# A change to a kernel

A Trainium2 kernel in Tile for eight cores. Each change is traced through the code before it is run; then its result is given, and at the end why.

## The inputs

From the reference program:

~~~python
D_MODEL = 1024
BATCH = 1
SEQ = 1024
DEPTH = 2
N_MIXERS = 2
NORM_EPS = 1e-5
DILATED_GROUPS = ((128, 1), (512, 4), (2048, 16))
N_GROUPS = len(DILATED_GROUPS)
ATTN_HEADS = 8
HEAD_DIM = D_MODEL // ATTN_HEADS
ATTN_WIDTH = ATTN_HEADS * HEAD_DIM
ATTN_IN = N_GROUPS * 3 * ATTN_WIDTH
ATTN_BLOCK = 128
ROPE_THETA = 10000.0
GLA_HEADS = 4
GLA_KEY_DIM = D_MODEL // 2
GLA_VAL_DIM = D_MODEL
GLA_DK = GLA_KEY_DIM // GLA_HEADS
GLA_DV = GLA_VAL_DIM // GLA_HEADS
GLA_GATE_RANK = 16
GLA_GATE_NORMALIZER = 16.0
GLA_CHUNK = 64
GLA_IN = 2 * GLA_KEY_DIM + 2 * GLA_VAL_DIM + GLA_GATE_RANK
D_FF = 4 * D_MODEL
kernel_name = "hybrid_dilated_attn_gla_sqrelu"
_drawn_inputs = setup_float32
def setup_float32(seed: int = 0) -> dict:
    key = jax.random.key(0)
    ks = jax.random.split(key, 16)
    n_attn = (DEPTH + 1) // N_MIXERS
    n_gla = DEPTH // N_MIXERS
    def w(k, shape, fan_in):
        return jax.random.normal(k, shape, jnp.float32) * (fan_in ** -0.5)
    def gain(k, shape):
        return 1.0 + 0.02 * jax.random.normal(k, shape, jnp.float32)
    return {
        "x": jax.random.normal(ks[0], (BATCH, SEQ, D_MODEL), jnp.float32),
        "norm_mix_w": gain(ks[1], (DEPTH, D_MODEL)),
        "norm_mlp_w": gain(ks[2], (DEPTH, D_MODEL)),
        "final_norm_w": gain(ks[3], (D_MODEL,)),
        "attn_w_in": w(ks[4], (n_attn, D_MODEL, ATTN_IN), D_MODEL),
        "attn_w_out": w(ks[5], (n_attn, ATTN_WIDTH, D_MODEL), ATTN_WIDTH),
        "gla_w_in": w(ks[6], (n_gla, D_MODEL, GLA_IN), D_MODEL),
        "gla_w_gate_up": w(ks[7], (n_gla, GLA_GATE_RANK, GLA_KEY_DIM), GLA_GATE_RANK),
        "gla_b_gate": 0.02 * jax.random.normal(ks[8], (n_gla, GLA_KEY_DIM), jnp.float32),
        "gla_norm_w": gain(ks[9], (n_gla, GLA_DV)),
        "gla_w_out": w(ks[10], (n_gla, GLA_VAL_DIM, D_MODEL), GLA_VAL_DIM),
        "mlp_w_up": w(ks[11], (DEPTH, D_MODEL, D_FF), D_MODEL),
        "mlp_w_down": w(ks[12], (DEPTH, D_FF, D_MODEL), D_FF),
    }
def setup_float32(seed=0):
    import zlib
    import numpy as np
    out = dict(_drawn_inputs(seed))
    spreads = {}
    factors = {'norm_mix_w': 2.924,
     'final_norm_w': 9.054,
     'gla_b_gate': 8.0,
     'gla_norm_w': 20.291,
     'norm_mlp_w': 2.728}
    for name, (base, spread) in spreads.items():
        noise = np.random.default_rng([zlib.crc32(name.encode()), seed]).standard_normal(out[name].shape)
        drawn = base * np.exp(spread * noise) if base else spread * noise
        out[name] = __import__('jax').numpy.asarray(drawn.astype(out[name].dtype))
    for name, factor in factors.items():
        out[name] = (out[name] * factor).astype(out[name].dtype)
    return out
def setup_inputs():
    return {k: jnp.asarray(v).astype(jnp.bfloat16) for k, v in setup_float32(0).items()}
~~~

## The kernel

This version passes the check below. Parts that the changes do not touch are left out, as marked.

~~~python
import numpy as np
import ml_dtypes
import concourse.bass as bass
from concourse import mybir
from concourse.libnrt import CoreAddress, get_dma_mask_from_physical
from concourse.replica_groups import logical_to_physical_core_id
BF = mybir.dt.bfloat16
F32 = mybir.dt.float32
F16 = mybir.dt.float16
U16 = mybir.dt.uint16
ACTF = mybir.ActivationFunctionType
ALU = mybir.AluOpType
AX = mybir.AxisListType
NEG = -1e30
EPS = 1e-5
NCORES = 8
def input_shard_spec():
    return {}
def _const_table():
    p = np.arange(128)[:, None]
    f = np.arange(128)[None, :]
    cols = {}
    parts = []
    off = 0
    def put(name, a):
        nonlocal off
        cols[name] = (off, a.shape[1])
        parts.append(a.astype(np.float32))
        off += a.shape[1]
    put("ones", np.ones((128, 128)))
    put("mneg", np.full((128, 128), -1.0 / 128))
    cur = np.where(f <= p, 0.0, NEG)
    prev = np.where(f >= p, 0.0, NEG)
    dead = np.full((128, 128), NEG)
    put("mq", np.concatenate([dead, cur, prev, cur, prev, cur], 1))
    same = (p % 2 == f % 2)
    put("mq2", np.where(same & (f <= p), 0.0, NEG))
    curT = np.where(p <= f, 0.0, NEG)
    prevT = np.where(p >= f, 0.0, NEG)
    put("mt", np.concatenate([curT, prevT, curT, prevT], 1))
    put("mt2", np.where(same & (p <= f), 0.0, NEG))
    pos = np.arange(1024, dtype=np.float32)
    inv = (np.float32(10000.0) ** (-np.arange(0, 128, 2, dtype=np.float32) / 128)).astype(np.float32)
    ang = pos[None, :] * inv[:, None]
    cos, sin = np.cos(ang), np.sin(ang)
    rope = np.concatenate([(p == f).astype(np.float32), np.concatenate([cos, cos], 0), np.concatenate([sin, -sin], 0)], 1).astype(np.float16)
    g = 1.0 / 16
    mbh = np.where((f >= 64) & (p >= 64) & (p <= f), g, 0.0) - np.where((f < 64) & (p > f) & (p < 64), g, 0.0)
    put("mbh", mbh)
    put("mend", np.where(p > f, g, 0.0))
    put("mcol", np.concatenate([np.where(p[:, :1] < 64, g, 0.0), np.full((128, 1), g)], 1))
    put("tri", np.where(p <= f, 1.0, 0.0))
    table = np.concatenate(parts, 1).astype(ml_dtypes.bfloat16)
    return table, cols, rope
def win(ap, dims, off=0):
    return bass.AP(tensor=ap.tensor, offset=ap.offset + off, ap=[list(ap.ap[0])] + [list(d) for d in dims])
def kernel(tc, ins, outs):
    nc = tc.nc
    PE, V, A, G, S = nc.tensor, nc.vector, nc.scalar, nc.gpsimd, nc.sync
    pid = nc.partition_id()
    table_np, cols, rope_np = _const_table()
    table = nc.inline_tensor(table_np, name="ctab")
    rtab = nc.inline_tensor(rope_np, name="ropetab")
    W = table_np.shape[1]
    x_d = ins["x"][0]
    out_d = outs[0][0]
    win_d = ins["attn_w_in"][0].rearrange("(k p) (c h d) -> p k c h d", p=128, c=9, h=8)
    A.preload_act_table_set("natural_log_exp_and_others")
    from contextlib import ExitStack
    with ExitStack() as st:
        const = st.enter_context(tc.sbuf_pool(name="const", bufs=1))
        ring = st.enter_context(tc.sbuf_pool(name="ring", bufs=13))
        glb = st.enter_context(tc.sbuf_pool(name="glb", bufs=1))
        acc = st.enter_context(tc.psum_pool(name="acc", bufs=4))
        wk = st.enter_context(tc.psum_pool(name="wk", bufs=4))
        def bank(pool=wk, dt=F32, name="bk"):
            return pool.tile([128, 512 if dt == F32 else 1024], dt, name=name, tag=pool.name if hasattr(pool, "name") else "b")
        def accb(dt=F32):
            return acc.tile([128, 512 if dt == F32 else 1024], dt, name="accb", tag="accb")
        def wkb(dt=F32):
            return wk.tile([128, 512 if dt == F32 else 1024], dt, name="wkb", tag="wkb")
        ct = const.tile([128, W], BF, name="ct")
        def C(name, a=0, b=None):
            o, n = cols[name]
            return ct[:, o + a:o + (n if b is None else b)]
        ct16 = const.tile([128, 128 + 2048], F16, name="ct16")
        ident16, cos_t, sin_t = ct16[:, 0:128], ct16[:, 128:1152], ct16[:, 1152:2176]
        identb = const.tile([128, 128], BF, name="identb")
        ident = identb[:]
        dmas = []
        gated = []
        sent = [None]
        GATED = 29
        pieces = []
        def slot(shape, dt=BF):
            return ring.tile(shape, dt, name="wp", tag="wp")
        def after(late_, first, why):
            tc.add_manual_dep(late_.ins, first.ins.name, mybir.DependencyInfo(mybir.DependencyClass.Sync, mybir.DependencyReason.DATA), reason=why)
        def stream(src, shape):
            t = slot(shape)
            d = S.dma_start(out=t[:], in_=src)
            if len(dmas) >= 2:
                after(d, dmas[-2], "few loads in flight")
            dmas.append(d)
            if len(dmas) == GATED + 1:
                gated.append(d)
            return t
        plan = []
        def rows_piece(w, i):
            return w.rearrange("(q k p) n -> q p k n", k=4, p=128)[i], [128, 4, 1024]
        def cols_piece(w, a):
            return w.rearrange("(k p) n -> p k n", p=128)[:, :, a:a + 512], [128, 8, 512]
# ... lines 113 to 128 left out
        def load_next():
            nonlocal plan_pos
            nm, i, src, shape = plan[plan_pos]
            got[nm, i] = stream(src, shape)
            plan_pos += 1
        attn_stack = ExitStack()
        ap_ = attn_stack.enter_context(tc.sbuf_pool(name="attn", bufs=1))
        rot = attn_stack.enter_context(tc.sbuf_pool(name="rot", bufs=3))
        xs = [slot([128, 4, 1024]) for _ in range(2)]
        xt = [xs[i // 4][:, i % 4, :] for i in range(8)]
        ws = [slot([128, 4, 8, 128]) for _ in range(2)]
        hslots = [slot([128, 4, 1024], F16) for _ in range(2)]
        order = [(2, 0), (2, 1), (1, 0), (1, 1), (0, 0), (0, 1), (2, 2), (1, 2), (0, 2)]
        wq = {gc: (ws[i // 4][:, i % 4, :, :] if i < 8 else ap_.tile([128, 8, 128], BF, name="wlast")[:]) for i, gc in enumerate(order)}
        nrow = const.tile([128, 128], BF, name="nrow")
        V.memset(nrow[:], 0.0)
        def load_x(i):
            S.dma_start(out=xt[i], in_=x_d[i * 128:(i + 1) * 128, :])
        def load_w(i):
            g, c = order[i]
            S.dma_start(out=wq[g, c], in_=win_d[:, :, g * 3 + c, bass.ds(pid, 1), :].rearrange("p k o d -> p k (o d)"))
        load_x(0)
        A.dma_start(out=ident16, in_=rtab[:, 0:128])
        A.dma_start(out=nrow[0:16, :], in_=ins["norm_mix_w"][:, :].rearrange("l (k p) -> (l k) p", p=128))
        A.dma_start(out=nrow[16:32, :], in_=ins["norm_mlp_w"][:, :].rearrange("l (k p) -> (l k) p", p=128))
        for i in range(1, 4):
            load_x(i)
        load_w(0)
        for i in range(4, 6):
            load_x(i)
        load_w(1)
        for i in range(6, 8):
            load_x(i)
        S.dma_start(out=ct16[:, 128:2176], in_=rtab[:, 128:2176])
        load_w(2)
        S.dma_start(out=ct[:], in_=table[:, :])
        for i in range(3, 9):
            load_w(i)
        V.tensor_copy(identb[:], ident16)
        xo = glb.tile([128, 1024], BF, name="xo")
        S.dma_start(out=xo[:], in_=x_d[bass.ds(pid * 128, 128), :])
        wlr = const.tile([128, 8, 128], BF, name="wlr")
        G.memset(wlr[:], 0.0)
        S.dma_start(out=wlr[:, :, 0:16], in_=ins["gla_w_in"][0].rearrange("(k p) n -> p k n", p=128)[:, :, 3072:3088])
        wup = const.tile([128, 512], BF, name="wup")
        G.memset(wup[:], 0.0)
        S.dma_start(out=wup[0:16, :], in_=ins["gla_w_gate_up"][0])
        bgb = const.tile([128, 512], BF, name="bgb")
        S.dma_start(out=bgb[:], in_=ins["gla_b_gate"][0:1, :].broadcast_to([128, 512]))
        gnb = const.tile([128, 256], BF, name="gnb")
        S.dma_start(out=gnb[:], in_=ins["gla_norm_w"][0:1, :].broadcast_to([128, 256]))
        fnb = const.tile([128, 1024], BF, name="fnb")
        S.dma_start(out=fnb[:], in_=ins["final_norm_w"][:].unsqueeze(0).broadcast_to([128, 1024]))
        ncol_ps = wkb(BF)
        PE.transpose(ncol_ps[:, 0:128], nrow[:], ident)
        ncol = const.tile([128, 32], BF, name="ncol")
        V.tensor_copy(ncol[:], ncol_ps[:, 0:32])
        epst = const.tile([128, 1], F32, name="epst")
        V.memset(epst[:], EPS)
        def rsqrt(out, ss, n):
            A.activation(out, ss, ACTF.Ln, scale=1.0 / n, bias=epst[:])
            A.activation(out, out, ACTF.Exp, scale=-0.5)
        ss0 = rot.tile([128, 8], F32, name="ss0", bufs=1)
        r0 = rot.tile([128, 8], F32, name="r0", bufs=1)
        xns, tps = {}, {}
        def squares(i):
            sq = rot.tile([128, 1024], BF, name="sq", bufs=1)
            A.activation(sq[:], xt[i], ACTF.Square, accum_out=ss0[:, i:i + 1])
        def roots(i):
            rsqrt(r0[:, i:i + 2], ss0[:, i:i + 2], 1024)
        def scale(i):
            xns[i] = rot.tile([128, 1024], F16, name="xn", bufs=4)
            (G if i % 2 else V).tensor_scalar(xns[i][:], xt[i], r0[:, i:i + 1], None, ALU.mult)
        def flip(i):
            tps[i] = wkb(F16)
            for k in range(8):
                PE.transpose(tps[i][:, k * 128:(k + 1) * 128], xns[i][:, k * 128:(k + 1) * 128], ident16)
        def place(i):
            for q in range(2):
                V.tensor_tensor(hslots[q][:, :, i * 128:(i + 1) * 128], tps[i][:, 512 * q:512 * q + 512].rearrange("p (k t) -> p k t", k=4),
                                ncol[:, 4 * q:4 * q + 4].unsqueeze(2).broadcast_to([128, 4, 128]), ALU.mult)
        hT = [hslots[k // 4][:, k % 4, :] for k in range(8)]
        qk = {}
        vt = {}
        def project_qk(g, c):
            t = ap_.tile([128, 1024], F16, name=f"qk{g}{c}")
            qk[g, c] = t
            for n in range(2):
                if g == 2:
                    ps = early[c, n]
                else:
                    ps = wkb()
                    for k in range(8):
                        PE.matmul(ps[:], wq[g, c][:, k, :], hT[k][:, n * 512:(n + 1) * 512], start=k == 0, stop=k == 7)
                raw = rot.tile([128, 512], F16, name="raw")
                A.copy(raw[:], ps[:])
                sl = slice(n * 512, (n + 1) * 512)
                tt = rot.tile([128, 512], F16, name="tt")
                V.tensor_tensor(tt[:], raw[:], cos_t[:, sl], ALU.mult)
                uu = rot.tile([128, 512], F16, name="uu")
                V.tensor_tensor(uu[0:64, :], raw[64:128, :], sin_t[64:128, sl], ALU.mult)
                V.tensor_tensor(uu[64:128, :], raw[0:64, :], sin_t[0:64, sl], ALU.mult)
                V.tensor_tensor(t[:, sl], tt[:], uu[:], ALU.add)
        def tok_ap(base, g, t):
            if g == 0:
                return base[:, t * 128:(t + 1) * 128]
            if g == 1:
                r, n = divmod(t, 2)
                return win(base, [[4, 128]], r + 512 * n)
            return win(base, [[8, 128]], t)
        def project_v(g):
            t = ap_.tile([128, 8, 128], F16, name=f"v{g}")
            vt[g] = t
            for h in range(2):
                ps = wkb()
                for j in range(4):
                    for k in range(8):
                        PE.matmul(ps[:, j * 128:(j + 1) * 128], tok_ap(hT[k], g, h * 4 + j), wq[g, 2][:, k, :],
                                  start=k == 0, stop=k == 7, skip_group_check=True)
                A.copy(t[:, h * 4:(h + 1) * 4, :].rearrange("p a b -> p (a b)"), ps[:])
        mcol = ap_.tile([128, 24], BF, name="mcol")
        def pass1(g):
            q, k_ = qk[g, 0][:], qk[g, 1][:]
            for b in range(2 if g == 2 else 4):
                ps = accb()
                if g == 2:
                    PE.matmul(ps[:], ident, C("mq2").unsqueeze(1).broadcast_to([128, 4, 128]), start=True, stop=False, skip_group_check=True)
                    for j in range(4):
                        t = 4 * b + j
                        PE.matmul(ps[:, j * 128:(j + 1) * 128], tok_ap(q, 2, t), tok_ap(k_, 2, t), start=False, stop=j == 3, skip_group_check=True)
                    V.tensor_reduce(mcol[:, 16 + 4 * b:20 + 4 * b], ps[:].rearrange("p (a f) -> p a f", a=4), AX.X, ALU.max)
                    continue
                first = g == 1 or b == 0
                PE.matmul(ps[:], ident, C("mq", 0, 512) if first else C("mq", 256, 768), start=True, stop=False, skip_group_check=True)
                for j in range(2):
                    t = 2 * b + j
                    lone = first and j == 0
                    qa = tok_ap(q, g, t)
                    if lone:
                        ka, oa = tok_ap(k_, g, t), ps[:, 128:256]
                    elif g == 0:
                        ka, oa = k_[:, (t - 1) * 128:(t + 1) * 128], ps[:, j * 256:(j + 1) * 256]
                    else:
                        ka, oa = win(k_, [[4, 256]], b), ps[:, 256:512]
                    PE.matmul(oa, qa, ka, start=False, stop=j == 1, skip_group_check=True)
                V.tensor_reduce(mcol[:, 8 * g + 2 * b:8 * g + 2 * b + 2], ps[:].rearrange("p (a f) -> p a f", a=2), AX.X, ALU.max)
        early = {}
        def early_proj(c, n, h):
            if h == 0:
                early[c, n] = accb()
            for k in range(8):
                PE.matmul(early[c, n][:, h * 256:(h + 1) * 256], wq[2, c][:, k, :], hT[k][:, n * 512 + h * 256:n * 512 + (h + 1) * 256],
                          start=h == 0 and k == 0, stop=h == 1 and k == 7, skip_group_check=True)
        ET = mybir.EngineType
        with tc.manual_schedule(engines={ET.PE, ET.DVE, ET.Activation}):
            for i in range(0, 8, 2):
                squares(i)
                squares(i + 1)
                roots(i)
                scale(i)
                scale(i + 1)
                flip(i)
                flip(i + 1)
                place(i)
                place(i + 1)
                if i >= 2:
                    for c in range(2):
                        early_proj(c, (i - 2) // 4, (i // 2 - 1) % 2)
            for c in range(2):
                early_proj(c, 1, 1)
        for i in range(9):
            load_next()
        for c in range(2):
            project_qk(2, c)
        pass1(2)
        for g in (1, 0):
            project_qk(g, 0)
            project_qk(g, 1)
            pass1(g)
        for g in (2, 1, 0):
            project_v(g)
        for i in range(4):
            load_next()
        mrow = ap_.tile([128, 1024], BF, name="mrow")
        for n in range(2):
            bs = []
            for g in range(3):
                ps = wkb()
                bs.append(ps)
                if g == 0:
                    for j in range(4):
                        t = 4 * n + j
                        PE.matmul(ps[:, j * 128:(j + 1) * 128], mcol[:, t:t + 1].broadcast_to([128, 128]), ident, start=j == 0, stop=j == 3, skip_group_check=True)
                elif g == 1:
                    for r in range(4):
                        PE.matmul(win(ps[:], [[4, 128]], r), mcol[:, 8 + 2 * r + n:9 + 2 * r + n].broadcast_to([128, 128]), ident, start=r == 0, stop=r == 3, skip_group_check=True)
# ... lines 325 to 328 left out
            m01 = rot.tile([128, 512], F32, name="m01", bufs=2)
# ... lines 330 to 332 left out
        SC = float(128 ** -0.5)
        num = [accb(), accb()]
        den = [accb(), accb()]
        started = [False, False]
        mr = mrow[:]
        def pv(half, out_dims, out_off, vg, pt, last=False):
            s = not started[half]
            started[half] = True
            PE.matmul(win(num[half][:], out_dims, out_off), vg, pt, start=s, stop=last, skip_group_check=True)
            PE.matmul(win(den[half][:], out_dims, out_off), C("ones"), pt, start=s, stop=last, skip_group_check=True)
        def expo(ps, n, nm):
            pt = rot.tile([128, 512], F16, name="pt")
            A.activation(pt[:, 0:n], ps[:, 0:n], ACTF.Exp, scale=SC)
            return pt
        mm = C("mneg")
        q, k_ = qk[2, 0][:], qk[2, 1][:]
        for b in range(2):
            ps = wkb()
            PE.matmul(ps[:], ident, C("mt2").unsqueeze(1).broadcast_to([128, 4, 128]), start=True, stop=False, skip_group_check=True)
            PE.matmul(ps[:], mm, win(mr, [[1, 4], [8, 128]], 4 * b), start=False, stop=False, skip_group_check=True)
            for j in range(4):
                t = 4 * b + j
                PE.matmul(ps[:, j * 128:(j + 1) * 128], tok_ap(k_, 2, t), tok_ap(q, 2, t), start=False, stop=j == 3, skip_group_check=True)
            pt = expo(ps, 512, f"p2{b}")
            for j in range(4):
                t = 4 * b + j
                for h in range(2):
                    pv(h, [[8, 64]], t, vt[2][:, t, :], pt[:, 128 * j + 64 * h:128 * j + 64 * h + 64])
        q, k_ = qk[1, 0][:], qk[1, 1][:]
        for r in range(4):
            ps = wkb()
            PE.matmul(ps[:, 0:384], ident, C("mt", 0, 384), start=True, stop=False, skip_group_check=True)
            PE.matmul(ps[:, 0:256], mm, win(mr, [[4, 256]], r), start=False, stop=False, skip_group_check=True)
            PE.matmul(ps[:, 256:384], mm, win(mr, [[4, 128]], r + 512), start=False, stop=False, skip_group_check=True)
            PE.matmul(ps[:, 0:256], tok_ap(k_, 1, 2 * r), win(q, [[4, 256]], r), start=False, stop=False, skip_group_check=True)
            PE.matmul(ps[:, 256:384], tok_ap(k_, 1, 2 * r + 1), win(q, [[4, 128]], r + 512), start=False, stop=True, skip_group_check=True)
            pt = expo(ps, 384, f"p1{r}")
            pv(0, [[4, 128]], r, vt[1][:, 2 * r, :], pt[:, 0:128])
            pv(1, [[4, 128]], r, vt[1][:, 2 * r, :], pt[:, 128:256])
            pv(1, [[4, 128]], r, vt[1][:, 2 * r + 1, :], pt[:, 256:384])
        oT = ap_.tile([128, 1024], F16, name="oT")
        def finish(h):
            ld = rot.tile([128, 512], F32, name="ld")
            A.activation(ld[:], den[h][:], ACTF.Ln)
            A.activation(ld[:], ld[:], ACTF.Exp, scale=-1.0)
            V.tensor_tensor(oT[:, h * 512:(h + 1) * 512], num[h][:], ld[:], ALU.mult)
        q, k_ = qk[0, 0][:], qk[0, 1][:]
        for b in range(4):
            ps = wkb()
            w2 = 512 if b < 3 else 384
            PE.matmul(ps[:, 0:w2], ident, C("mt", 0, w2), start=True, stop=False, skip_group_check=True)
            if b < 3:
                PE.matmul(ps[:], mm, win(mr, [[128, 2], [1, 256]], 256 * b), start=False, stop=False, skip_group_check=True)
            else:
                PE.matmul(ps[:, 0:256], mm, mr[:, 768:1024], start=False, stop=False, skip_group_check=True)
                PE.matmul(ps[:, 256:384], mm, mr[:, 896:1024], start=False, stop=False, skip_group_check=True)
            for j in range(2):
                t = 2 * b + j
                wd = 256 if t < 7 else 128
                PE.matmul(ps[:, j * 256:j * 256 + wd], tok_ap(k_, 0, t), q[:, t * 128:t * 128 + wd], start=False, stop=j == 1, skip_group_check=True)
            pt = expo(ps, w2, f"p0{b}")
            for j in range(2):
                t = 2 * b + j
                o = j * 256
                v_ = vt[0][:, t, :]
                if t == 7:
                    pv(1, [[1, 128]], 384, v_, pt[:, o:o + 128], last=True)
                elif t == 3:
                    pv(0, [[1, 128]], 384, v_, pt[:, o:o + 128], last=True)
                    pv(1, [[1, 128]], 0, v_, pt[:, o + 128:o + 256])
                else:
                    pv(t // 4, [[1, 256]], (t % 4) * 128, v_, pt[:, o:o + 256])
            if b == 1:
                finish(0)
        finish(1)
        oall = glb.tile([128, 8, 128], F16, name="oall")
        with tc.collective(replica_groups=[list(range(8))], shared_outs=[oall[:]], sems=1) as cc:
            inc = cc.remote_dma_broadcast_einops(oall[:], oT[:].rearrange("p (s t) -> p s t", s=8), remote_sem=cc.sems[0], rearrange="R p S f -> S p R f")
            cc.wait_inc(cc.sems[0], inc, acquire=[oall[:]])
        attn_stack.close()
        late = st.enter_context(tc.sbuf_pool(name="late", bufs=1, reuse_waits="tile"))
        def piece(nm, i):
            while (nm, i) not in got:
                load_next()
            return got[nm, i]
        def half(a, n):
            return a[:, n * 512:(n + 1) * 512]
        def transposed(xb, wcol, nm):
            t = late.tile([128, 8, 128], BF, name=nm, tag="hTl", bufs=2)
            tp = wkb(BF)
            for k in range(8):
                PE.transpose(tp[:, k * 128:(k + 1) * 128], xb[:, k * 128:(k + 1) * 128], ident)
            for n in range(2):
                src = tp[:, n * 512:(n + 1) * 512].rearrange("p (k t) -> p k t", k=4)
                if wcol is None:
                    V.tensor_copy(t[:, 4 * n:4 * n + 4, :], src)
                else:
                    V.tensor_tensor(t[:, 4 * n:4 * n + 4, :], src, wcol[:, 4 * n:4 * n + 4].unsqueeze(2).broadcast_to([128, 4, 128]), ALU.mult)
            return t
        def row_rstd(xs, nm):
            sq = late.tile([128, 1024], BF, name="sqj", tag="sqj")
            ss = late.tile([128, 2], F32, name=nm + "ss")
            for n in range(2):
                A.activation(half(sq, n), half(xs, n), ACTF.Square, accum_out=ss[:, n:n + 1])
            sm = late.tile([128, 1], F32, name=nm + "sm")
            V.tensor_tensor(sm[:], ss[:, 0:1], ss[:, 1:2], ALU.add)
            r = late.tile([128, 1], F32, name=nm)
            rsqrt(r[:], sm[:], 1024)
            return r
        def residual(ys, scal, xprev, nm):
            xb = late.tile([128, 1024], BF, name=nm + "b", tag="xb")
            xf = late.tile([128, 1024], F32, name=nm + "f", tag="xf", bufs=2)
            for dst in (xb, xf):
                for n in range(2):
                    if scal is None:
                        V.tensor_tensor(half(dst, n), ys[n][:], half(xprev, n), ALU.add)
                    else:
                        V.scalar_tensor_tensor(half(dst, n), ys[n][:], scal[:], half(xprev, n), ALU.mult, ALU.add)
            return xb, xf
        def mlp(l, xb, xf, wcol):
            r = row_rstd(xb, f"mr{l}")
            r2 = late.tile([128, 1], F32, name=f"mr2{l}")
# ... lines 455 to 457 left out
            aT = late.tile([128, 32, 128], BF, name=f"aT{l}", tag="aT")
            def down(i, ns=(0, 1)):
                w = piece(f"dn{l}", i)
                for kk in range(4):
                    kf = 4 * i + kk
                    for n in ns:
                        PE.matmul(ys[n][:], aT[:, kf, :], w[:, kk, n * 512:(n + 1) * 512], start=kf == 0, stop=kf == 31)
            for i in range(8):
# ... lines 466 to 470 left out
                z = rel.tile([128, 512], F32, name="z")
# ... lines 472 to 480 left out
            return residual(ys, r2, xf, f"mx{l}")
        rel = st.enter_context(tc.sbuf_pool(name="rel", bufs=2, reuse_waits="tile"))
        ys = [accb(), accb()]
        for h in range(8):
# ... lines 485 to 494 left out
        lrT = late.tile([128, 128], BF, name="lrT")
# ... lines 496 to 498 left out
        z = late.tile([128, 512], F32, name="zg", tag="zg")
        V.scalar_tensor_tensor(z[:], gk_ps[:], gr[:], bgb[:], ALU.mult, ALU.add)
        za = late.tile([128, 512], F32, name="za", tag="za")
# ... lines 502 to 504 left out
        ls = late.tile([128, 512], F16, name="ls")
        V.scalar_tensor_tensor(ls[:], z[:], 0.0, za[:], ALU.min, ALU.subtract)
        def proj(nm, a):
            w = piece(nm, a)
            ps = wkb()
            for k in range(8):
                PE.matmul(ps[:], gT[:, k, :], w[:, k, :], start=k == 0, stop=k == 7)
            return ps
        ET_ = {ET.DVE, ET.Activation}
        with tc.manual_schedule(engines=ET_):
# ... lines 515 to 517 left out
            ebe = late.tile([128, 512], F32, name="ebe")
# ... lines 519 to 522 left out
            ecol = late.tile([128, 4, 2], F32, name="ecol")
            A.activation(ecol[:], col_ps[:, 0:8].rearrange("p (h c) -> p h c", c=2), ACTF.Exp)
            kC = late.tile([128, 512], BF, name="kC")
            V.scalar_tensor_tensor(kC[:], k_ps[:], gr[:], ebe[:], ALU.mult, ALU.mult)
            umine = glb.tile([128, 8, 130], BF, name="umine")
# ... lines 528 to 531 left out
            v = late.tile([128, 1024], F16, name="gv")
# ... lines 533 to 541 left out
            uin = late.tile([128, 8, 130], BF, name="uin")
# ... lines 543 to 547 left out
            eb = late.tile([128, 512], F32, name="eb")
            A.activation(eb[:], bh_ps[:], ACTF.Exp)
            enb = late.tile([128, 512], F32, name="enb")
            A.activation(enb[:], bh_ps[:], ACTF.Exp, scale=-1.0)
            kh = late.tile([128, 512], BF, name="kh")
            V.scalar_tensor_tensor(kh[:], k_ps[:], gr[:], enb[:], ALU.mult, ALU.mult)
            grq = late.tile([128, 1], F32, name="grq")
            V.tensor_scalar(grq[:], gr[:], SC, None, ALU.mult)
            q_ps = proj("q", 0)
            qh = late.tile([128, 512], BF, name="qh")
# ... lines 558 to 563 left out
            khT = late.tile([128, 512], BF, name="khT")
            V.tensor_copy(khT[:], tp[:, 0:512])
            qhT = late.tile([128, 512], BF, name="qhT")
            A.copy(qhT[:], tp[:, 512:1024])
            dsum = late.tile([128, 8], F32, name="dsum")
            V.tensor_tensor(dsum[:], uin[:, :, 128], uin[:, :, 129], ALU.add)
            sout = glb.tile([128, 8, 128], BF, name="sout")
            V.memset(sout[:, 0, :], 0.0)
            sfull = late.tile([128, 6, 128], F32, name="sfull")
# ... lines 573 to 576 left out
            sin = late.tile([128, 1024], BF, name="sin")
            with tc.collective(replica_groups=[list(range(8))], shared_outs=[sin[:]], sems=1) as cc:
                inc = cc.remote_dma_broadcast_einops(sin[:].rearrange("p (r f) -> p r f", r=8), sout[:], remote_sem=cc.sems[0], rearrange="R p S f -> S p R f")
                cc.wait_inc(cc.sems[0], inc, acquire=[sin[:]])
            qw = late.tile([128, 512], BF, name="qw")
            for h in range(4):
# ... lines 583 to 586 left out
            aTm = late.tile([128, 4, 128], BF, name="aTm")
# ... lines 588 to 592 left out
            gate = late.tile([128, 1024], BF, name="gate")
            for n in range(2):
                ps = proj("g", 2048 + 512 * n)
                zz = late.tile([128, 512], F32, name="zz", tag="zg")
                V.tensor_scalar(zz[:], ps[:], gr[:], -80.0, ALU.mult, ALU.max)
                sg = late.tile([128, 512], F32, name="sg", tag="za")
# ... lines 599 to 606 left out
        og = late.tile([128, 1024], BF, name="og")
        for n in range(2):
            sso = late.tile([128, 2], F32, name=f"sso{n}")
            for j in range(2):
                sj = rel.tile([128, 256], BF, name="sj")
                A.activation(sj[:], o_ps[n][:, j * 256:(j + 1) * 256], ACTF.Square, accum_out=sso[:, j:j + 1])
            ro = late.tile([128, 2], F32, name=f"ro{n}")
# ... lines 614 to 627 left out
        NP = 4
        CW = 1024 // NP
        fin = late.tile([128, NP, 7, CW], BF, name="fin")
# ... lines 631 to 633 left out
        x4 = late.tile([128, 1024], F32, name="x4", tag="xf", bufs=2)
        x4w = [late.tile([128, 512], F32, name="x4w", tag=t) for t in ("zg", "za")]
        ss = late.tile([128, 2], F32, name="frss")
        for n in range(2):
            V.scalar_tensor_tensor(half(x4, n), ys[n][:], r2[:], half(x3f, n), ALU.mult, ALU.add)
            sq = late.tile([128, 512], BF, name="sqf", tag="sqj")
            A.activation(sq[:], half(x4, n), ACTF.Square, accum_out=ss[:, n:n + 1])
            V.tensor_tensor(x4w[n][:], half(x4, n), half(fnb, n), ALU.mult)
        sm = late.tile([128, 1], F32, name="frsm")
        V.tensor_tensor(sm[:], ss[:, 0:1], ss[:, 1:2], ALU.add)
        fr = late.tile([128, 1], F32, name="fr")
        rsqrt(fr[:], sm[:], 1024)
        mine = glb.tile([128, NP, CW], BF, name="mine")
# ... lines 647 to 671 left out
        S.dma_start(out=out_d[0:128, :], in_=mine[:].rearrange("p c d -> p (c d)"))
# ... lines 673 to 675 left out
~~~

## The check

Each version is built for the chip and then run in the instruction-level simulator with its race detector on. The run must end, and the outputs must be finite and agree with the reference within bounds. A version can fail by a data race, a semaphore race, a deadlock, NaN or inf, wrong values, a read of memory that it has not written, or a refusal by the build. The simulator fills memory that was never written with NaN and refuses most reads of bytes that still belong to an earlier tile. Tile gives a tile its slot at its first write; tiles of one tag take their slots in the order in which the code first writes them, while other ready work may be reordered; a deadlock over slots is found when the kernel is built.

## Change 1, to the kernel above

~~~diff
--- before.py
+++ after.py
@@ -28,7 +28,6 @@
         parts.append(a.astype(np.float32))
         off += a.shape[1]
     put("ones", np.ones((128, 128)))
-    put("mneg", np.full((128, 128), -1.0 / 128))
     cur = np.where(f <= p, 0.0, NEG)
     prev = np.where(f >= p, 0.0, NEG)
     dead = np.full((128, 128), NEG)
@@ -38,12 +37,12 @@
     curT = np.where(p <= f, 0.0, NEG)
     prevT = np.where(p >= f, 0.0, NEG)
     put("mt", np.concatenate([curT, prevT, curT, prevT], 1))
-    put("mt2", np.where(same & (p <= f), 0.0, NEG))
+    put("mt2", np.tile(np.where(same & (p <= f), 0.0, NEG), (1, 4)))
     pos = np.arange(1024, dtype=np.float32)
     inv = (np.float32(10000.0) ** (-np.arange(0, 128, 2, dtype=np.float32) / 128)).astype(np.float32)
     ang = pos[None, :] * inv[:, None]
     cos, sin = np.cos(ang), np.sin(ang)
-    rope = np.concatenate([(p == f).astype(np.float32), np.concatenate([cos, cos], 0), np.concatenate([sin, -sin], 0)], 1).astype(np.float16)
+    rope = np.concatenate([np.concatenate([cos, cos], 0), np.concatenate([sin, -sin], 0)], 1).astype(np.float16)
     g = 1.0 / 16
     mbh = np.where((f >= 64) & (p >= 64) & (p <= f), g, 0.0) - np.where((f < 64) & (p > f) & (p < 64), g, 0.0)
     put("mbh", mbh)
@@ -61,6 +60,7 @@
     table_np, cols, rope_np = _const_table()
     table = nc.inline_tensor(table_np, name="ctab")
     rtab = nc.inline_tensor(rope_np, name="ropetab")
+    itab = nc.inline_tensor(np.eye(128).astype(ml_dtypes.bfloat16), name="identtab")
     W = table_np.shape[1]
     x_d = ins["x"][0]
     out_d = outs[0][0]
@@ -83,8 +83,8 @@
         def C(name, a=0, b=None):
             o, n = cols[name]
             return ct[:, o + a:o + (n if b is None else b)]
-        ct16 = const.tile([128, 128 + 2048], F16, name="ct16")
-        ident16, cos_t, sin_t = ct16[:, 0:128], ct16[:, 128:1152], ct16[:, 1152:2176]
+        ct16 = const.tile([128, 2048], F16, name="ct16")
+        cos_t, sin_t = ct16[:, 0:1024], ct16[:, 1024:2048]
         identb = const.tile([128, 128], BF, name="identb")
         ident = identb[:]
         dmas = []
@@ -136,35 +136,45 @@
         rot = attn_stack.enter_context(tc.sbuf_pool(name="rot", bufs=3))
         xs = [slot([128, 4, 1024]) for _ in range(2)]
         xt = [xs[i // 4][:, i % 4, :] for i in range(8)]
-        ws = [slot([128, 4, 8, 128]) for _ in range(2)]
-        hslots = [slot([128, 4, 1024], F16) for _ in range(2)]
+        ws = [slot([128, 4, 8, 128], F16) for _ in range(2)]
+        hslots = [slot([128, 4, 1024]) for _ in range(2)]
         order = [(2, 0), (2, 1), (1, 0), (1, 1), (0, 0), (0, 1), (2, 2), (1, 2), (0, 2)]
-        wq = {gc: (ws[i // 4][:, i % 4, :, :] if i < 8 else ap_.tile([128, 8, 128], BF, name="wlast")[:]) for i, gc in enumerate(order)}
+        wq = {gc: (ws[i // 4][:, i % 4, :, :] if i < 8 else ap_.tile([128, 8, 128], F16, name="wlast")[:]) for i, gc in enumerate(order)}
+        wraw = {}
         nrow = const.tile([128, 128], BF, name="nrow")
         V.memset(nrow[:], 0.0)
         def load_x(i):
             S.dma_start(out=xt[i], in_=x_d[i * 128:(i + 1) * 128, :])
         def load_w(i):
             g, c = order[i]
-            S.dma_start(out=wq[g, c], in_=win_d[:, :, g * 3 + c, bass.ds(pid, 1), :].rearrange("p k o d -> p k (o d)"))
+            wraw[g, c] = rot.tile([128, 8, 128], BF, name="wraw", bufs=4)
+            S.dma_start(out=wraw[g, c][:], in_=win_d[:, :, g * 3 + c, bass.ds(pid, 1), :].rearrange("p k o d -> p k (o d)"))
+        def weigh(i, eng):
+            eng.tensor_tensor(wq[order[i]], wraw[order[i]][:], ncol[:, 0:8].unsqueeze(2).broadcast_to([128, 8, 128]), ALU.mult)
         load_x(0)
-        A.dma_start(out=ident16, in_=rtab[:, 0:128])
+        A.dma_start(out=identb[:], in_=itab[:, :])
         A.dma_start(out=nrow[0:16, :], in_=ins["norm_mix_w"][:, :].rearrange("l (k p) -> (l k) p", p=128))
         A.dma_start(out=nrow[16:32, :], in_=ins["norm_mlp_w"][:, :].rearrange("l (k p) -> (l k) p", p=128))
-        for i in range(1, 4):
+        load_x(1)
+        load_w(0)
+        load_x(2)
+        load_x(3)
+        load_w(1)
+        for i in range(4, 8):
             load_x(i)
-        load_w(0)
-        for i in range(4, 6):
-            load_x(i)
-        load_w(1)
-        for i in range(6, 8):
-            load_x(i)
-        S.dma_start(out=ct16[:, 128:2176], in_=rtab[:, 128:2176])
+        S.dma_start(out=ct16[:], in_=rtab[:, :])
         load_w(2)
         S.dma_start(out=ct[:], in_=table[:, :])
-        for i in range(3, 9):
-            load_w(i)
-        V.tensor_copy(identb[:], ident16)
+        load_w(3)
+        ncol_ps = wkb(BF)
+        PE.transpose(ncol_ps[:, 0:128], nrow[:], ident)
+        ncol = const.tile([128, 32], BF, name="ncol")
+        V.tensor_copy(ncol[:], ncol_ps[:, 0:32])
+        epst = const.tile([128, 1], F32, name="epst")
+        V.memset(epst[:], EPS)
+        def rsqrt(out, ss, n):
+            A.activation(out, ss, ACTF.Ln, scale=1.0 / n, bias=epst[:])
+            A.activation(out, out, ACTF.Exp, scale=-0.5)
         xo = glb.tile([128, 1024], BF, name="xo")
         S.dma_start(out=xo[:], in_=x_d[bass.ds(pid * 128, 128), :])
         wlr = const.tile([128, 8, 128], BF, name="wlr")
@@ -179,37 +189,42 @@
         S.dma_start(out=gnb[:], in_=ins["gla_norm_w"][0:1, :].broadcast_to([128, 256]))
         fnb = const.tile([128, 1024], BF, name="fnb")
         S.dma_start(out=fnb[:], in_=ins["final_norm_w"][:].unsqueeze(0).broadcast_to([128, 1024]))
-        ncol_ps = wkb(BF)
-        PE.transpose(ncol_ps[:, 0:128], nrow[:], ident)
-        ncol = const.tile([128, 32], BF, name="ncol")
-        V.tensor_copy(ncol[:], ncol_ps[:, 0:32])
-        epst = const.tile([128, 1], F32, name="epst")
-        V.memset(epst[:], EPS)
-        def rsqrt(out, ss, n):
-            A.activation(out, ss, ACTF.Ln, scale=1.0 / n, bias=epst[:])
-            A.activation(out, out, ACTF.Exp, scale=-0.5)
         ss0 = rot.tile([128, 8], F32, name="ss0", bufs=1)
         r0 = rot.tile([128, 8], F32, name="r0", bufs=1)
-        xns, tps = {}, {}
+        tps = {}
         def squares(i):
             sq = rot.tile([128, 1024], BF, name="sq", bufs=1)
             A.activation(sq[:], xt[i], ACTF.Square, accum_out=ss0[:, i:i + 1])
         def roots(i):
             rsqrt(r0[:, i:i + 2], ss0[:, i:i + 2], 1024)
-        def scale(i):
-            xns[i] = rot.tile([128, 1024], F16, name="xn", bufs=4)
-            (G if i % 2 else V).tensor_scalar(xns[i][:], xt[i], r0[:, i:i + 1], None, ALU.mult)
         def flip(i):
-            tps[i] = wkb(F16)
+            tps[i] = wkb(BF)
             for k in range(8):
-                PE.transpose(tps[i][:, k * 128:(k + 1) * 128], xns[i][:, k * 128:(k + 1) * 128], ident16)
+                PE.transpose(tps[i][:, k * 128:(k + 1) * 128], xt[i][:, k * 128:(k + 1) * 128], ident)
         def place(i):
             for q in range(2):
-                V.tensor_tensor(hslots[q][:, :, i * 128:(i + 1) * 128], tps[i][:, 512 * q:512 * q + 512].rearrange("p (k t) -> p k t", k=4),
-                                ncol[:, 4 * q:4 * q + 4].unsqueeze(2).broadcast_to([128, 4, 128]), ALU.mult)
+                V.tensor_copy(hslots[q][:, :, i * 128:(i + 1) * 128], tps[i][:, 512 * q:512 * q + 512].rearrange("p (k t) -> p k t", k=4))
         hT = [hslots[k // 4][:, k % 4, :] for k in range(8)]
+        r64 = rot.tile([128, 8], F32, name="r64", bufs=1)
+        rhi = rot.tile([128, 8], BF, name="rhi", bufs=1)
+        rlo = rot.tile([128, 8], BF, name="rlo", bufs=1)
+        rline = ap_.tile([1, 1024], F32, name="rline")
+        for n in range(2):
+            c4 = slice(4 * n, 4 * n + 4)
+            V.tensor_scalar(r64[:, c4], r0[:, c4], 64.0, None, ALU.mult)
+            V.tensor_copy(rhi[:, c4], r64[:, c4])
+            V.tensor_tensor(rlo[:, c4], r64[:, c4], rhi[:, c4], ALU.subtract)
+            ps = wkb()
+            for j in range(4):
+                i = 4 * n + j
+                for k, part in enumerate((rhi, rlo)):
+                    PE.matmul(ps[:, j * 128:(j + 1) * 128], part[:, i:i + 1].broadcast_to([128, 128]), ident, start=j == 0 and k == 0, stop=j == 3 and k == 1, skip_group_check=True)
+            for tab in (cos_t, sin_t):
+                V.tensor_tensor(tab[:, n * 512:(n + 1) * 512], ps[:], tab[:, n * 512:(n + 1) * 512], ALU.mult)
+            A.copy(rline[:, n * 512:(n + 1) * 512], ps[0:1, :])
         qk = {}
         vt = {}
+        rcol = {0: r0}
         def project_qk(g, c):
             t = ap_.tile([128, 1024], F16, name=f"qk{g}{c}")
             qk[g, c] = t
@@ -221,7 +236,7 @@
                     for k in range(8):
                         PE.matmul(ps[:], wq[g, c][:, k, :], hT[k][:, n * 512:(n + 1) * 512], start=k == 0, stop=k == 7)
                 raw = rot.tile([128, 512], F16, name="raw")
-                A.copy(raw[:], ps[:])
+                A.activation(raw[:], ps[:], ACTF.Copy, scale=1.0 / 64)
                 sl = slice(n * 512, (n + 1) * 512)
                 tt = rot.tile([128, 512], F16, name="tt")
                 V.tensor_tensor(tt[:], raw[:], cos_t[:, sl], ALU.mult)
@@ -236,6 +251,17 @@
                 r, n = divmod(t, 2)
                 return win(base, [[4, 128]], r + 512 * n)
             return win(base, [[8, 128]], t)
+        def norm_columns():
+            one = const.tile([1, 1], F32, name="one")
+            V.memset(one[:], 1.0 / 64)
+            ps = wkb()
+            for g in (1, 2):
+                for t in range(8):
+                    i = 8 * (g - 1) + t
+                    PE.matmul(ps[:, i:i + 1], tok_ap(rline[:], g, t), one[:], start=i == 0, stop=i == 15, skip_group_check=True)
+            for g in (1, 2):
+                rcol[g] = ap_.tile([128, 8], F32, name=f"rcol{g}")
+                V.tensor_copy(rcol[g][:], ps[:, 8 * (g - 1):8 * g])
         def project_v(g):
             t = ap_.tile([128, 8, 128], F16, name=f"v{g}")
             vt[g] = t
@@ -245,7 +271,8 @@
                     for k in range(8):
                         PE.matmul(ps[:, j * 128:(j + 1) * 128], tok_ap(hT[k], g, h * 4 + j), wq[g, 2][:, k, :],
                                   start=k == 0, stop=k == 7, skip_group_check=True)
-                A.copy(t[:, h * 4:(h + 1) * 4, :].rearrange("p a b -> p (a b)"), ps[:])
+                V.tensor_tensor(t[:, h * 4:(h + 1) * 4, :], ps[:].rearrange("p (a b) -> p a b", a=4),
+                                rcol[g][:, h * 4:(h + 1) * 4].unsqueeze(2).broadcast_to([128, 4, 128]), ALU.mult)
         mcol = ap_.tile([128, 24], BF, name="mcol")
         def pass1(g):
             q, k_ = qk[g, 0][:], qk[g, 1][:]
@@ -282,20 +309,28 @@
         ET = mybir.EngineType
         with tc.manual_schedule(engines={ET.PE, ET.DVE, ET.Activation}):
             for i in range(0, 8, 2):
-                squares(i)
-                squares(i + 1)
+                for j in (i, i + 1):
+                    squares(j)
+                    flip(j)
+                    place(j)
                 roots(i)
-                scale(i)
-                scale(i + 1)
-                flip(i)
-                flip(i + 1)
-                place(i)
-                place(i + 1)
-                if i >= 2:
-                    for c in range(2):
-                        early_proj(c, (i - 2) // 4, (i // 2 - 1) % 2)
+                if i == 0:
+                    weigh(0, V)
+                if i == 2:
+                    weigh(1, V)
+                    early_proj(0, 0, 0)
+                    early_proj(0, 0, 1)
+                if i == 4:
+                    early_proj(1, 0, 0)
+                    early_proj(1, 0, 1)
             for c in range(2):
+                early_proj(c, 1, 0)
                 early_proj(c, 1, 1)
+        weigh(2, G)
+        for i in range(4, 9):
+            load_w(i)
+            weigh(i - 1, G)
+        weigh(8, G)
         for i in range(9):
             load_next()
         for c in range(2):
@@ -305,6 +340,7 @@
             project_qk(g, 0)
             project_qk(g, 1)
             pass1(g)
+        norm_columns()
         for g in (2, 1, 0):
             project_v(g)
         for i in range(4):
@@ -344,12 +380,17 @@
             pt = rot.tile([128, 512], F16, name="pt")
             A.activation(pt[:, 0:n], ps[:, 0:n], ACTF.Exp, scale=SC)
             return pt
-        mm = C("mneg")
+        def joined(mask, maxes):
+            t = rot.tile([128, 512], BF, name="joined", bufs=4)
+            for o, w, src in maxes:
+                V.tensor_tensor(t[:, o:o + w] if len(src.shape) == 2 else t[:, o:o + w].rearrange("p (a b) -> p a b", a=src.shape[1]),
+                                mask[:, o:o + w] if len(src.shape) == 2 else mask[:, o:o + w].rearrange("p (a b) -> p a b", a=src.shape[1]), src, ALU.subtract)
+            return t
         q, k_ = qk[2, 0][:], qk[2, 1][:]
         for b in range(2):
             ps = wkb()
-            PE.matmul(ps[:], ident, C("mt2").unsqueeze(1).broadcast_to([128, 4, 128]), start=True, stop=False, skip_group_check=True)
-            PE.matmul(ps[:], mm, win(mr, [[1, 4], [8, 128]], 4 * b), start=False, stop=False, skip_group_check=True)
+            jt = joined(C("mt2"), [(0, 512, win(mr, [[1, 4], [8, 128]], 4 * b))])
+            PE.matmul(ps[:], ident, jt[:], start=True, stop=False, skip_group_check=True)
             for j in range(4):
                 t = 4 * b + j
                 PE.matmul(ps[:, j * 128:(j + 1) * 128], tok_ap(k_, 2, t), tok_ap(q, 2, t), start=False, stop=j == 3, skip_group_check=True)
@@ -361,9 +402,8 @@
         q, k_ = qk[1, 0][:], qk[1, 1][:]
         for r in range(4):
             ps = wkb()
-            PE.matmul(ps[:, 0:384], ident, C("mt", 0, 384), start=True, stop=False, skip_group_check=True)
-            PE.matmul(ps[:, 0:256], mm, win(mr, [[4, 256]], r), start=False, stop=False, skip_group_check=True)
-            PE.matmul(ps[:, 256:384], mm, win(mr, [[4, 128]], r + 512), start=False, stop=False, skip_group_check=True)
+            jt = joined(C("mt"), [(0, 256, win(mr, [[4, 256]], r)), (256, 128, win(mr, [[4, 128]], r + 512))])
+            PE.matmul(ps[:, 0:384], ident, jt[:, 0:384], start=True, stop=False, skip_group_check=True)
             PE.matmul(ps[:, 0:256], tok_ap(k_, 1, 2 * r), win(q, [[4, 256]], r), start=False, stop=False, skip_group_check=True)
             PE.matmul(ps[:, 256:384], tok_ap(k_, 1, 2 * r + 1), win(q, [[4, 128]], r + 512), start=False, stop=True, skip_group_check=True)
             pt = expo(ps, 384, f"p1{r}")
@@ -371,21 +411,22 @@
             pv(1, [[4, 128]], r, vt[1][:, 2 * r, :], pt[:, 128:256])
             pv(1, [[4, 128]], r, vt[1][:, 2 * r + 1, :], pt[:, 256:384])
         oT = ap_.tile([128, 1024], F16, name="oT")
-        def finish(h):
-            ld = rot.tile([128, 512], F32, name="ld")
-            A.activation(ld[:], den[h][:], ACTF.Ln)
+        def finish(q):
+            h, o = q // 2, (q % 2) * 256
+            ld = rot.tile([128, 256], F32, name="ld")
+            A.activation(ld[:], den[h][:, o:o + 256], ACTF.Ln)
             A.activation(ld[:], ld[:], ACTF.Exp, scale=-1.0)
-            V.tensor_tensor(oT[:, h * 512:(h + 1) * 512], num[h][:], ld[:], ALU.mult)
+            V.tensor_tensor(oT[:, q * 256:(q + 1) * 256], num[h][:, o:o + 256], ld[:], ALU.mult)
         q, k_ = qk[0, 0][:], qk[0, 1][:]
         for b in range(4):
             ps = wkb()
-            w2 = 512 if b < 3 else 384
-            PE.matmul(ps[:, 0:w2], ident, C("mt", 0, w2), start=True, stop=False, skip_group_check=True)
             if b < 3:
-                PE.matmul(ps[:], mm, win(mr, [[128, 2], [1, 256]], 256 * b), start=False, stop=False, skip_group_check=True)
+                w2 = 512
+                jt = joined(C("mt"), [(0, 512, win(mr, [[128, 2], [1, 256]], 256 * b))])
             else:
-                PE.matmul(ps[:, 0:256], mm, mr[:, 768:1024], start=False, stop=False, skip_group_check=True)
-                PE.matmul(ps[:, 256:384], mm, mr[:, 896:1024], start=False, stop=False, skip_group_check=True)
+                w2 = 384
+                jt = joined(C("mt"), [(0, 256, mr[:, 768:1024]), (256, 128, mr[:, 896:1024])])
+            PE.matmul(ps[:, 0:w2], ident, jt[:, 0:w2], start=True, stop=False, skip_group_check=True)
             for j in range(2):
                 t = 2 * b + j
                 wd = 256 if t < 7 else 128
@@ -400,11 +441,16 @@
                 elif t == 3:
                     pv(0, [[1, 128]], 384, v_, pt[:, o:o + 128], last=True)
                     pv(1, [[1, 128]], 0, v_, pt[:, o + 128:o + 256])
+                elif t == 5:
+                    pv(1, [[1, 128]], 128, v_, pt[:, o:o + 128], last=True)
+                    pv(1, [[1, 128]], 256, v_, pt[:, o + 128:o + 256])
                 else:
                     pv(t // 4, [[1, 256]], (t % 4) * 128, v_, pt[:, o:o + 256])
             if b == 1:
                 finish(0)
-        finish(1)
+                finish(1)
+            if b >= 2:
+                finish(b)
         oall = glb.tile([128, 8, 128], F16, name="oall")
         with tc.collective(replica_groups=[list(range(8))], shared_outs=[oall[:]], sems=1) as cc:
             inc = cc.remote_dma_broadcast_einops(oall[:], oT[:].rearrange("p (s t) -> p s t", s=8), remote_sem=cc.sems[0], rearrange="R p S f -> S p R f")
~~~

### Trace

1. The hunks in order.
   - Table: `mneg` goes; `mt2` becomes four copies, 512 columns; `rope` loses its identity block.
   - `itab`: a new inline bf16 identity. `ct16` shrinks to 2048 columns, with `cos_t` and `sin_t` re-sliced.
   - Loads: `ws` and `wlast` become F16, `hslots` BF. New `wraw` (pool `rot`, bufs=4) and `weigh`. `identb` is loaded by DMA. `ncol`, `epst` and `rsqrt` move up.
   - Normalisation: `scale` and tag `xn` go; `flip` transposes `xt`; `place` is a copy. New `r64`, `rhi`, `rlo`, `rline`, and a loop over n that scales `cos_t` and `sin_t` and fills `rline`, using one `wkb` bank per trip.
   - `project_qk` copies with scale 1/64. New `norm_columns` with `one` and `rcol`; `project_v` multiplies by `rcol[g]`.
   - The manual-schedule block is reordered; `weigh` calls and `load_w(4..8)` follow it.
   - `joined` (tag `joined`, bufs=4) replaces the `mneg` matmuls.
   - `finish` works in quarters, with a split at t == 5.

2. Tables. The new `C("mt2")` is 512 wide, matching its only use, `joined(C("mt2"), [(0, 512, ...)])`. `mneg` has no remaining printed reader, since `mm = C("mneg")` is removed too. `ident16` is gone with its readers: `flip` uses `ident`, and the `V.tensor_copy(identb[:], ident16)` line is deleted. `identb` is now written by `A.dma_start(out=identb[:], in_=itab[:, :])` ahead of the `ncol_ps` transpose.

3. Do the `wraw` slots run out? `load_w(0)` to `load_w(3)` fill four. `load_w(4)` comes after the manual block, in which `weigh(0, V)` reads wraw 0. Trip i=4 loads 4 and then does `weigh(3, G)`; i=5 needs wraw 1, read by `weigh(1, V)`; i=6 needs wraw 2, read by `weigh(2, G)`; i=8 needs wraw 4, read by `weigh(4, G)` in trip 5. Every release is written before its reuse, and `weigh(8, G)` closes the last one. GpSimd reads only SBUF here: `wraw`, `ncol`, `wq`.

4. `weigh` shapes: out [128,8,128] F16, in [128,8,128] BF, `ncol[:, 0:8]` broadcast to the same shape. `ncol` is written by `V.tensor_copy(ncol[:], ncol_ps[:, 0:32])`, above every call. The gain is indexed by k and partition, the contraction index of `w`, so folding it into the weight is algebraically right.

5. Manual block by hand.
   - i=0: squares, flip and place of tiles 0 and 1, `roots(0)` writing r0 columns 0:2, then `weigh(0, V)`.
   - i=2: tiles 2 and 3, `roots(2)`, `weigh(1, V)`, and `early_proj(0, 0, 0)` and `(0, 0, 1)`, which read tokens 0..511, just placed.
   - i=4: `early_proj(1, 0, *)` with `wq[2, 1]` from `weigh(1, V)`.
   - i=6 ends the tiles; then n=1 for both c.
   The accumulators are four `accb` tiles for four slots. `flip` writes BF from BF `xt`, eight aligned runs of 128. The weights and rows agree.

6. Now the norm factors. Who writes `r0` before `V.tensor_scalar(r64[:, c4], r0[:, c4], 64.0, None, ALU.mult)`? The only writer is `roots`, through `rsqrt(r0[:, i:i + 2], ss0[:, i:i + 2], 1024)`. `roots` is only a def at this point; its calls are in the manual block, `roots(i)` for i = 0, 2, 4, 6.
   The `for n in range(2):` loop with `r64` stands directly after `hT = [...]` and before `qk = {}`, at the same indentation as both. It is inside no function. Python therefore records it at once, ahead of `def project_qk`, `def pass1`, `def early_proj` and the `with tc.manual_schedule` block.
   Trip n=0 reads r0 columns 0:4 and n=1 reads 4:8, with no write recorded for any of the eight.

7. Could the scheduler still place those reads after `roots`? Dependencies come from access history in traced order. A read traced ahead of the write gets a write-after-read edge: `roots` must wait for the `r64` reads, not the reverse. `manual_schedule` covers only the later block, and no `add_manual_dep` names these instructions. So the order is fixed the wrong way on every schedule. `r0` has also had no first write, hence no slot of its own at the time of the read.
   If the build lets it through, the bytes are never-written memory of the pool, filled with NaN. That value would go to `rhi`, `rlo`, through the matmul into `ps`, and into `cos_t`, `sin_t` and `rline`.

8. Is `ss0` perhaps filled earlier, or `r0` memset? The lines are `ss0 = rot.tile(...)` and `r0 = rot.tile(...)` with no memset; `epst` alone gets one. The suspicion stands as a finding: a read of unwritten `r0`.

9. The rest, briefly. In the n loop, `part[:, i:i + 1].broadcast_to([128, 128])` against `ident` gives row j at free position j, with rhi and rlo accumulating. The first matmul alone has start, and later columns find their bits cleared, as the Trainium skill's PSUM page describes for groups sharing a bank. The table multiply has one PSUM input, which that page allows on VectorE.

10. `norm_columns`: lhsT is [1,128] F32, rhs [1,1] F32, out a column of `ps`; 16 columns with start at i=0 only. `tok_ap(rline[:], 2, 7)` ends at 7 + 8·127 = 1023, in bounds. It is called ahead of `project_v`, so `rcol[1]` and `rcol[2]` exist.

11. `joined`: for b=0, n-dimensional sources [128,4,128] and [128,2,256] match the rearranged mask. With w2 = 384 only columns 0:384 are written, and only `jt[:, 0:384]` is read. Subtracting `mr` directly equals the removed -1/128 sum over 128 partitions if the rows of `mrow` agree; lines 325 to 332 are partly left out.

12. `finish`: quarter 2 covers half 1 columns 0:256; the writes by t=3, t=4 (0:256) and t=5 (128:256) all precede `finish(2)` at b=2. Later writes go to 256:512 of the same bank, and Tile serialises same-bank pairs of two engines within one tile. Quarter 3 follows t=7. Legal.

13. Space: `wraw` takes 4·2048 bytes as `xn` did, `joined` adds 4096, `rline` 4096 and `ld` saves 3072. Growth is small and the total cannot be formed.

14. Weighing. One fault is certain on every schedule: the `r64` loop reads all of `r0` before the first `roots` call is traced. It should be met as a read of a tile without written data, either as the build finds no slot behind the tile or as the simulator sees unwritten bytes. NaN downstream would be the same fault seen later, so that class ranks second. The forecast is a failure through reading memory never written.

Verdict before the run: it reads memory that it has not written, or goes out of bounds (chance of passing: 3 in 100).

### Result

The version read memory that it had not written, or went out of bounds.

~~~text
concourse.bass_interp.WorkerFailure: Worker process crashed during simulation: 1 (exit code 1), 2 (exit code 1), 3 (exit code 1), 4 (exit code 1), 5 (exit code 1), 6 (exit code 1), 8 (exit code 1)
Worker 1 raised RuntimeError: Attempt to read data for sbuf tensor r0_177 (id: 30) accessed memory that's uninitialized
(The other workers' errors are in this exception's `raised`, and on stderr.)
~~~

## Trying a fix

Step 6 found this fault: the tensor `r0_177` (id 30) that worker 1 reports as uninitialized is `r0`, read by the `r64` loop before any `roots` call. The loop must run after `roots(6)` and before `project_qk` reads the tables, so it becomes a function called there.

~~~diff
--- before.py
+++ after.py
@@ -210,5 +210,5 @@
         rlo = rot.tile([128, 8], BF, name="rlo", bufs=1)
         rline = ap_.tile([1, 1024], F32, name="rline")
-        for n in range(2):
+        def norm_lines(n):
             c4 = slice(4 * n, 4 * n + 4)
             V.tensor_scalar(r64[:, c4], r0[:, c4], 64.0, None, ALU.mult)
@@ -327,4 +327,6 @@
                 early_proj(c, 1, 0)
                 early_proj(c, 1, 1)
+        for n in range(2):
+            norm_lines(n)
         weigh(2, G)
         for i in range(4, 9):
~~~

All eight columns of `r0` are then written before `r64` reads them, and both tables and `rline` are ready before `project_qk` and `norm_columns`. No tile is added, and the two `wkb` banks follow eight `tps` banks, each freed by `place`. The unrun part is the risk: the fp32 matmuls of `norm_columns`, the quarter reads of `finish` in an open bank, and the rounding of the unnormalised path. Chance of passing: 80 in 100.

The patched version passed the check.

The run confirms the cure on the simulator: the trips now read `r0` after its writes; the patched version was not run on a chip. Nothing of the change is given up. "Must run after `roots(6)`" holds for trip n=1 alone: trip n=0 reads columns 0:4, which `roots(0)` and `roots(2)` write, so its call could stand earlier in the block. The printed lines show no other place to mend.

## Why change 1 failed

The deciding rule is Tile's recorded order, which the code shows: in straight code without a manual dependency, a read of a tile depends on a write of it only if that write is recorded ahead of the read. The check's refusal of unwritten bytes makes the missing write visible. The other readers of `r0`, the `Exp` inside `rsqrt` and `rcol[0]` in `project_v`, come after writes of the columns they read. The first kernel has no such loop; there `scale(i)` reads `r0` after `roots(i)`.

On a chip. The failing version would compute wrong values (not run): by the code, stale bytes instead of reciprocal roots would scale `cos_t` and `sin_t` and fill `rline`.

The trace in hindsight. The forecast before the first run was right. Step 6 decided it by placing the loop ahead of the `roots` calls, and step 7 ruled out rescue by the scheduler. Where step 6 says that the loop is inside no function, it can only mean none of the inner ones: the loop stands in the body of `kernel`.

The recounts hold: `load_w(8)` reuses the slot of wraw 4, released by `weigh(4, G)` in trip 5; the strided `rline` read ends at 1023; `ld` saves 3 · 1024 = 3072 bytes. Two slips change nothing in the argument. Step 3 lists `wq` among what GpSimd reads, though `weigh` writes it. Step 8 says that `epst` alone gets a memset, though `nrow`, `wlr` and `wup` among others get one too; `ss0` and `r0` indeed get none.

Steps 7 and 14 left open whether the build would object for lack of a slot. The result settles this: the build accepted the version and the simulator stopped at `r0`, before any NaN was reported. Step 11 rested on the partly left-out `mrow` lines, and the patched version passes with `joined` as it stands. Step 13 formed no total, and the patched version, which has the same tiles, fits.

To carry over. When a change adds or moves a read of a tile that an inner function writes, find the call, not the def, that writes the bytes read, and check that this call is recorded earlier; Tile orders dependent accesses by the recorded order.
